# A change to a kernel

A Trainium2 kernel in raw Bass. Each change is traced through the code before it is run; then its result is given, and at the end why.

## The inputs

From the reference program:

~~~python
D_MODEL = 1024
BATCH = 1
SEQ = 512
DEPTH = 1
N_META = 16
ATT_HEADS = 8
ATT_KV_HEADS = 2
ATT_HEAD_DIM = 64
ATT_REP = ATT_HEADS // ATT_KV_HEADS
WINDOW = 128
BLOCK = 128
GLA_HEADS = 4
GLA_DK = 64
GLA_DV = 128
GLA_RANK = 16
GLA_TAU = 16.0
GLA_CHUNK = 64
N_DIR = 2
ATT_WIDTH = ATT_HEADS * ATT_HEAD_DIM
ATT_KV_WIDTH = ATT_KV_HEADS * ATT_HEAD_DIM
GLA_QK_WIDTH = GLA_HEADS * GLA_DK
GLA_WIDTH = GLA_HEADS * GLA_DV
MIX_WIDTH = ATT_WIDTH + GLA_WIDTH
PROJ_WIDTHS = (ATT_WIDTH, ATT_KV_WIDTH, ATT_KV_WIDTH, GLA_QK_WIDTH, GLA_QK_WIDTH, GLA_WIDTH, GLA_WIDTH, N_DIR * GLA_RANK)
IN_WIDTH = sum(PROJ_WIDTHS)
SPLIT_POINTS = tuple(int(v) for v in np.cumsum(PROJ_WIDTHS)[:-1])
D_FF = 2816
LN_EPS = 1e-5
DN_ALPHA = (2.0 * DEPTH) ** 0.25
DN_BETA = (8.0 * DEPTH) ** -0.25
kernel_name = "hymba_swa_gla_macaron_deepnorm_encoder"
_drawn_inputs = setup_inputs
def setup_inputs(seed: int = 0) -> dict:
    key = jax.random.key(seed)
    ks = jax.random.split(key, 24)
    nrm = jax.random.normal
    f32 = jnp.float32
    def gain(k, shape):
        return 1.0 + 0.02 * nrm(k, shape, f32)
    def small(k, shape, s=0.02):
        return s * nrm(k, shape, f32)
    return {
        'x': nrm(ks[0], (BATCH, SEQ, D_MODEL), f32),
        'meta_tokens': nrm(ks[1], (N_META, D_MODEL), f32),
        'ln_in_g': gain(ks[2], (D_MODEL,)),
        'ln_in_b': small(ks[3], (D_MODEL,)),
        'ffn1_ln_g': gain(ks[4], (DEPTH, D_MODEL)),
        'ffn1_ln_b': small(ks[5], (DEPTH, D_MODEL)),
        'ffn1_w_gate': nrm(ks[6], (DEPTH, D_MODEL, D_FF), f32) * D_MODEL ** -0.5,
        'ffn1_w_up': nrm(ks[7], (DEPTH, D_MODEL, D_FF), f32) * D_MODEL ** -0.5,
        'ffn1_w_down': nrm(ks[8], (DEPTH, D_FF, D_MODEL), f32) * (D_FF ** -0.5 * DN_BETA),
        'w_in': nrm(ks[9], (DEPTH, D_MODEL, IN_WIDTH), f32) * D_MODEL ** -0.5,
        'attn_sink': small(ks[10], (DEPTH, ATT_HEADS), 0.5),
        'gla_gate_w2': nrm(ks[11], (DEPTH, N_DIR, GLA_RANK, GLA_QK_WIDTH), f32) * GLA_RANK ** -0.5,
        'gla_gate_b': small(ks[12], (DEPTH, N_DIR, GLA_QK_WIDTH), 0.1),
        'gla_norm_g': gain(ks[13], (DEPTH, GLA_DV)),
        'w_out': nrm(ks[14], (DEPTH, MIX_WIDTH, D_MODEL), f32) * (MIX_WIDTH ** -0.5 * DN_BETA),
        'mix_ln_g': gain(ks[15], (DEPTH, D_MODEL)),
        'mix_ln_b': small(ks[16], (DEPTH, D_MODEL)),
        'ffn2_w_gate': nrm(ks[17], (DEPTH, D_MODEL, D_FF), f32) * D_MODEL ** -0.5,
        'ffn2_w_up': nrm(ks[18], (DEPTH, D_MODEL, D_FF), f32) * D_MODEL ** -0.5,
        'ffn2_w_down': nrm(ks[19], (DEPTH, D_FF, D_MODEL), f32) * (D_FF ** -0.5 * DN_BETA),
        'ffn2_ln_g': gain(ks[20], (DEPTH, D_MODEL)),
        'ffn2_ln_b': small(ks[21], (DEPTH, D_MODEL)),
    }
def setup_inputs(seed=0):
    import zlib
    import numpy as np
    out = dict(_drawn_inputs(seed))
    spreads = {}
    factors = {'attn_sink': 25.626,
     'gla_gate_b': 6.229,
     'gla_norm_g': 23.912,
     'mix_ln_g': 2.828,
     'mix_ln_b': 2.817,
     'ffn2_ln_g': 8.71,
     'ffn2_ln_b': 8.111}
    for name, (base, spread) in spreads.items():
        noise = np.random.default_rng([zlib.crc32(name.encode()), seed]).standard_normal(out[name].shape)
        drawn = base * np.exp(spread * noise) if base else spread * noise
        out[name] = __import__('jax').numpy.asarray(drawn.astype(out[name].dtype))
    for name, factor in factors.items():
        out[name] = (out[name] * factor).astype(out[name].dtype)
    return out
~~~

## The kernel

This version passes the check below. Parts that the changes do not touch are left out, as marked.

~~~python
import itertools
from contextlib import ExitStack
import numpy as np
import concourse.bass as bass
from concourse import mybir
F32 = mybir.dt.float32
F16 = mybir.dt.float16
I32 = mybir.dt.int32
ALU = mybir.AluOpType
ACT = mybir.ActivationFunctionType
AX = mybir.AxisListType
LARGEST = bass.bass_isa.ReduceOp.max
P = 128
D_MODEL, SEQ, N_META = 1024, 512, 16
T = SEQ + N_META
HALF = T // 2
KD = D_MODEL // P
D_FF = 2816
KF = D_FF // P
HEADS, GROUPS, DH = 8, 2, 64
REP = HEADS // GROUPS
WINDOW = BLOCK = 128
NB = SEQ // BLOCK
G_HEADS, DK, DV, RANK, TAU = 4, 64, 128, 16, 16.0
N_DIR = 2
PAIRS = G_HEADS * DK // P
CH = 88
NCH = T // CH
MID = CH // 2
EPS = 1e-5
ALPHA = 2.0 ** 0.25
NEG = -1e30
EXP_LIMIT = 40.0 * TAU
SINK_COL = N_META
KEYS = T + 1
S_MID = N_META + 1 + 3 * BLOCK
S_END = N_META + 1 + 2 * BLOCK
C_G = [0, 16, 32, 48]
C_B = [8, 24, 40, 56]
C_NORM = 64
C_GATE = 65
C_SINK = 69
N_PAR = C_SINK + HEADS
N_GU, N_DN = KF, KD
IN_COLS = [N_DIR * RANK + 2 * P] + [2 * P] * 8
N_IN, N_OUT = len(IN_COLS), KD // 2
GU = [0, N_GU + N_DN + N_IN + N_OUT]
DN = [GU[0] + N_GU, GU[1] + N_GU]
IN0 = DN[0] + N_DN
OUT0 = IN0 + N_IN
GU_COLS = 2 * KD * P
DN_COLS = KF * P
OUT_COLS = KD * 2 * P
SLOT = DN_COLS
N_CONST = 5
N_TOK = SEQ // P
PRODUCTS = ((0, 0), (1, 0), (0, 1))
EXP_MASK = 0x7F800000
# ... lines 59 to 67 stand in the diff
LN_DONE = {1: 0, 2: 2 * KD, 3: 3 * KD}
X_DONE = {0: 0, 1: KD, 2: 3 * KD}
HID, HID_B, MIX = [0, 3], [1, 4], 2
N_FOUND = 5
N_XF = XF_FOUND + N_FOUND
# ... lines 73 to 80 stand in the diff
def slopes():
    return [2.0 ** (-8.0 * (i + 1) / HEADS) for i in range(HEADS)]
def build(nc, x_in, meta_in, params, rel_in, head_in, ident_in, masks_in, reset_in, w2_in,
          gate, up, down, w_in, w_out, out):
    with ExitStack() as ctx:
        def sb(name, shape, dt=F32):
            return ctx.enter_context(nc.sbuf_tensor(name, shape, dt))
        def sem(name):
            return ctx.enter_context(nc.semaphore(name))
        PS = ctx.enter_context(nc.psum_tensor("PS", [P, 8, 512], F32))
        H = sb("H", [P, KD, T])
        X = sb("X", [P, KD, T])
        xs = sb("xs", [P, 2, KD, T], F16)
        stage = sb("stage", [P, 2, SLOT])
        wsp = sb("wsp", [P, 2, 2, SLOT], F16)
        big = sb("big", [P, (KF + 2) * T])
        hid = big[:, :].rearrange("p (m t) -> p m t", m=KF + 2)
        hid_s = big[:, :].bitcast(F16).rearrange("p (m s t) -> p m s t", m=KF + 2, s=2)
        tmp_a = sb("tmp_a", [P, 2, T])
        tmp_b = sb("tmp_b", [P, 2, T])
        stats = sb("stats", [P, 2, T])
        std, rstd = stats[:, 0, :], stats[:, 1, :]
        cmax = sb("cmax", [P, 2])
        call = sb("call", [P, 2])
        cexp = sb("cexp", [P, 2], I32)
        cneg = sb("cneg", [P, 2], I32)
        wscale = sb("wscale", [P, 2])
        winv = sb("winv", [P, 2])
        oscale = sb("oscale", [P, 2])
        oscale_b = sb("oscale_b", [P, 2])
        bmax = sb("bmax", [P, 6])
        ball = sb("ball", [P, 6])
        bound = sb("bound", [P, 3])
        bexp = sb("bexp", [P, 3], I32)
        bneg = sb("bneg", [P, 3], I32)
        xscale = sb("xscale", [P, 3])
        xinv = sb("xinv", [P, N_XF])
        par_s = sb("par_s", [P, 48])
        hmax = sb("hmax", [P, KF])
        hm = sb("hm", [P, N_FOUND])
        hall = sb("hall", [P, N_FOUND])
        hexp = sb("hexp", [P, N_FOUND], I32)
        hneg = sb("hneg", [P, N_FOUND], I32)
        hscale = sb("hscale", [P, N_FOUND])
        hinv = sb("hinv", [P, N_FOUND])
        mmax = sb("mmax", [P, G_HEADS + 2])
        mbound = sb("mbound", [P, 4])
        ones = sb("ones", [P, P])
        ones_dv = sb("ones_dv", [P, P])
        eps = sb("eps", [P, 2])
        par = sb("par", [P, N_PAR])
        ident = sb("ident", [P, P])
        masks = sb("masks", [CH, N_DIR, CH])
        reset = sb("reset", [P, T])
# ... lines 135 to 146 left out
        pools = {"big": [big, 0, (KF + 2) * T], "arena": [arena, 0, 9616],
# ... lines 148 to 248 left out
        silu_ready = sem("silu_ready")
# ... lines 250 to 273 left out
        hid_done = sem("hid_done")
# ... lines 275 to 349 left out
        def unit_keys(n):
            blocks = [b for b in (n - 1, n, n + 1) if 0 <= b < NB]
            lo, hi = SINK_COL + 1 + BLOCK * blocks[0], SINK_COL + 1 + BLOCK * (blocks[-1] + 1)
            runs = [(0, hi)] if blocks[0] == 0 else [(0, SINK_COL + 1), (lo, hi)]
# ... lines 354 to 358 left out
        def unit_cols(u):
            return sum(hi - lo for lo, hi in unit_keys(UNITS[u][0])[0])
# ... lines 361 to 388 left out
        def _(sp):
            def load_gu(f, m, slot):
                sp.dma_start(stage[:, slot, 0:KD * P], gate[f][m]).then_inc(w_loaded[slot], 16)
                sp.dma_start(stage[:, slot, KD * P:GU_COLS], up[f][m]).then_inc(w_loaded[slot], 16)
# ... lines 393 to 401 left out
            for f in range(2):
                for m in range(2):
                    if f:
                        sp.wait_ge(w_ready, GU[f] + m - 1)
                        load_gu(f, m, (GU[f] + m) % 2)
                with sp.Fori(0, (N_GU - 2) // 2) as i:
                    for t in range(2):
                        sp.wait_ge(w_ready, GU[f] + 1 + t + 2 * i)
                        load_gu(f, 2 * i + 2 + t, (GU[f] + t) % 2)
                for n, q in enumerate(DN_ORDER):
                    sp.wait_ge(w_ready, DN[f] + n - 1)
                    load_halves(down[f][q], (DN[f] + n) % 2, DN_COLS)
# ... lines 414 to 426 left out
        def _(pe):
# ... lines 428 to 475 left out
            def gu_tile(c, slot, m, s, f, first=False):
                pe.wait_ge(w_ready, c + 1)
                pe.wait_ge(hid_done, KF * f + m + 1)
# ... lines 479 to 502 left out
            def down_tile(f, q, h=None, between=None):
# ... lines 504 to 508 left out
                for k in range(KF):
                    if between is not None and k == between[0]:
                        between[1]()
                    if k == KF_A:
                        mm.then_inc(res_ready, 1)
                        if q < 2:
                            pe.wait_ge(hid_done, 2 + KF * (f + 1))
                    if q == 0:
                        pe.wait_ge(hs_ready, KF * f + k + 1)
                    bank = 4 * (k >= KF_A) + (2 * s if h is None else 1 + s)
                    for wp, xp in PRODUCTS:
                        w, x = w_down(f, q, wp)[:, k * P:(k + 1) * P], hid_s[:, k, xp, :]
                        flags = dict(start=k in (0, KF_A) and wp + xp == 0, stop=k + 1 in (KF_A, KF) and xp == 1)
# ... lines 522 to 529 left out
            def ffn(f):
                for m in range(2):
                    gu_tile(GU[f] + m, (GU[f] + m) % 2, m, m, f, first=m == 0)
                with pe.Fori(0, (N_GU - 2) // 2) as i:
                    for t in range(2):
                        gu_tile(GU[f] + 2 + t + 2 * i, (GU[f] + t) % 2, 2 * i + 2 + t, t, f)
                pe.wait_ge(hid_done, 2 + KF * (f + 1) - 1)
# ... lines 537 to 541 left out
                down_tile(f, 7, 0, (KF - 3, lambda: sum_tiles(L, 0)))
                down_tile(f, 5, 1, (5, lambda: mean(L, 0)))
                down_tile(f, 6, 1, (6, lambda: square_sums(L, 0)))
                down_tile(f, 7, 1, (KF - 3, lambda: sum_tiles(L, 1)))
# ... lines 546 to 587 left out
            def proj_half(n, part):
# ... lines 589 to 593 left out
                elif kind == "av":
                    pe.wait_ge(proj_done, n + 2)
                    for t in range(2 * part, 2 * part + 2):
                        lo = N_META + BLOCK * t
                        mm = proj_products(n, PS[:, 0, P * t:P * (t + 1)], (P, lo, lo + BLOCK), True)
# ... lines 599 to 664 left out
            def outputs(j, c):
# ... lines 666 to 674 left out
                for a in range(2):
# ... lines 676 to 680 left out
                    for d in dirs:
                        step = c if d == 0 else NCH - 1 - c
                        mm = nc.tensor.matmul(dst, state[j][rows, d, step, :], chunk(q_ex[j][rows, d, :], c),
# ... lines 684 to 780 left out
            def att_scores(u):
# ... lines 782 to 788 left out
                for g in range(GROUPS):
# ... lines 790 to 793 left out
                    for lo, hi in runs:
                        mm = nc.tensor.matmul(dst[:, col:col + hi - lo], q, kT[rows, lo:hi], start=True, stop=True)
                        col += hi - lo
                mm.then_inc(s_ready, 1)
            def att_transposes(u):
                n, j = UNITS[u]
                _, blocks = unit_keys(n)
                for g in range(GROUPS):
# ... lines 802 to 810 left out
                    for b, lo in enumerate([0] + [SINK_COL + 1 + BLOCK * b for b in range(len(blocks))]):
                        mm = nc.tensor.transpose(PS[:, 4 + i % 3, b * P:(b + 1) * P], p[:, lo:lo + P], ident[:, :])
# ... lines 813 to 880 left out
        def _(act):
# ... lines 882 to 904 left out
            def start_tokens():
# ... lines 906 to 920 left out
                split_hi(0, 0, GU_COLS)
# ... lines 922 to 925 left out
                for k in range(KD):
                    if k == 5:
                        split_hi(GU[0] + 1, 1, GU_COLS)
                    x = PS[:, 4 + k % 4, 0:SEQ]
                    act.wait_ge(tok_turned, k + 1)
                    nc.scalar.activation(xs[:, 0, k, N_META:T], x, ACT.Identity, scale=par_s[:, C_G[0] + k:C_G[0] + k + 1],
                                         bias=par_s[:, C_B[0] + k:C_B[0] + k + 1]).then_inc(x_hi, 1)
                    if k % 2 == 0:
                        nc.scalar.activation(H[:, k, N_META:T], x, ACT.Identity, scale=par[:, C_G[0] + k:C_G[0] + k + 1],
                                             bias=par[:, C_B[0] + k:C_B[0] + k + 1]).then_inc(h_in, 1)
            def layer_norm(L, chunk=None):
                nc.scalar.activation(warm[:, L + 1:L + 2], eps[:, 1:2], ACT.Sqrt).then_inc(warmed, 1)
                for h in range(2):
                    for k in range(KD):
                        square(L, h, k)
                    act.wait_ge(sq_added, sq_before(L, h + 1) if h == 0 else sq_before(L, 1) + KD)
                    nc.scalar.activation(std[:, token_half(L, h)], PS[:, ln_bank(L, 1, h), 0:ln_width(L)], ACT.Sqrt,
                                         bias=eps[:, 1:2]).then_inc(std_ready, 1)
                t = ln_cols(L)
                for k in range(KD):
                    if chunk is not None and k == KD // 2:
                        split_hi(*chunk)
                    x = X[:, k, t]
                    act.wait_ge(normed, ln_late(L, k) + 1)
                    if L < 3:
                        nc.scalar.activation(xs[:, 0, k, t], x, ACT.Identity, scale=par_s[:, C_G[L] + k:C_G[L] + k + 1],
                                             bias=par_s[:, C_B[L] + k:C_B[L] + k + 1]).then_inc(x_hi, 1)
                    nc.scalar.activation(H[:, k, t], x, ACT.Identity, scale=par[:, C_G[L] + k:C_G[L] + k + 1],
                                         bias=par[:, C_B[L] + k:C_B[L] + k + 1]).then_inc(h_ready, 1)
            def layer_norm_half(L, h):
                if h == 0:
                    nc.scalar.activation(warm[:, L + 1:L + 2], eps[:, 1:2], ACT.Sqrt).then_inc(warmed, 1)
                for k in range(KD):
                    square(L, h, k)
                act.wait_ge(sq_added, sq_before(L, h + 1) if h == 0 else sq_before(L, 1) + KD)
                nc.scalar.activation(std[:, token_half(L, h)], PS[:, ln_bank(L, 1, h), 0:ln_width(L)], ACT.Sqrt,
                                     bias=eps[:, 1:2]).then_inc(std_ready, 1)
                t = token_half(L, h)
                for k in range(KD):
                    x = X[:, k, t]
                    act.wait_ge(normed, ln_late(L, KD * h + k) + 1)
                    if L < 3:
                        nc.scalar.activation(xs[:, 0, k, t], x, ACT.Identity, scale=par_s[:, C_G[L] + k:C_G[L] + k + 1],
                                             bias=par_s[:, C_B[L] + k:C_B[L] + k + 1]).then_inc(x_hi, 1)
                    nc.scalar.activation(H[:, k, t], x, ACT.Identity, scale=par[:, C_G[L] + k:C_G[L] + k + 1],
                                         bias=par[:, C_B[L] + k:C_B[L] + k + 1]).then_inc(h_ready, 1)
            def split_hi(c, slot, cols):
                act.wait_ge(w_scale, 4 * c + 3)
                nc.scalar.activation(wsp[:, slot, 0, 0:cols], stage[:, slot, 0:cols], ACT.Copy,
                                     scale=wscale[:, slot:slot + 1]).then_inc(w_hi, 1)
            def silu_tile(c, slot, m, s, f):
                act.wait_ge(gu_ready, KF * f + m + 1)
                act.wait_ge(out_scale, c + 1)
                nc.scalar.activation(tokens(f, tmp_a[:, s, :]), acc(f, 4 * s), ACT.Silu,
                                     scale=oscale[:, slot:slot + 1]).then_inc(silu_ready, 1)
            def ffn(f):
                for m in range(2):
                    c = GU[f] + m
# ... lines 984 to 990 stand in the diff
                        silu_tile(c, slot, 2 * i + 2 + t, t, f)
                def hidden_hi(first, last):
                    for m in range(first, last):
                        i = HID[f] if m < KF_A else HID_B[f]
                        if m in (0, KF_A):
                            act.wait_ge(h_step, 4 * i + 3)
                            act.wait_ge(hid_done, 2 + KF * f + (KF_A if m == 0 else KF))
                        if m >= 2:
# ... lines 999 to 1019 stand in the diff
                    if q < N_FULL:
                        act.wait_ge(res_ready_b, N_RES * f + q - 1)
                    act.wait_ge(w_scale, 4 * c + 3)
                    nc.scalar.activation(w_down(f, q, 0), stage[:, c % 2, 0:DN_COLS], ACT.Copy,
                                         scale=wscale[:, c % 2:c % 2 + 1]).then_inc(w_hi, 1)
                if f == 0:
                    for n in range(2):
                        act.wait_ge(res_ready_b, N_FULL - n)
                        split_hi(IN0 + n, (IN0 + n) % 2, KD * IN_COLS[n])
                for h in range(2):
                    layer_norm_half(2 * f + 1, h)
            def proj_out(n):
                kind, i, c, _ = TILES[n]
                bank = EARLY[n] if n < 4 else 2 * (n % 2) if n < GG else n % 2
                slot = (IN0 + c) % 2
                back = oscale[:, slot:slot + 1]
                def out(dst, src, func=ACT.Copy):
                    return nc.scalar.activation(dst, src, func, scale=back[0:src.shape[0]])
                act.wait_ge(proj_ready, n + 1)
                act.wait_ge(out_scale, IN0 + c + 1)
                if kind == "z":
                    last = out(halves(zT), pair(bank, Z))
                elif kind == "g":
                    last = out(sg[:, i, N_META:T], PS[:, bank, 0:SEQ], ACT.Silu)
                elif kind == "gv":
                    last = out(gv[:, i % NCH, 2 * P * (i // NCH):2 * P * (i // NCH + 1)], PS[0:CH, bank, 0:2 * P])
                elif kind == "aq":
                    act.wait_ge(q_scale, i + 1)
                    back = qscale[:, i:i + 1]
                    last = out(qT[:, i, N_META:T], PS[:, bank, 0:SEQ])
                elif kind == "ak":
                    out(kT[:, 0:N_META], PS[:, 1, 0:N_META])
                    out(kT[:, N_META + 1:HALF + 1], PS[:, 1, N_META:HALF])
                    last = out(kT[:, HALF + 1:KEYS], PS[:, 0, 0:HALF])
                elif kind == "av":
                    out(av[:, 1:NB + 1, :], PS[:, 0, :].rearrange("p (t n) -> p t n", n=P))
                    last = out(av[0:N_META, 0, :], PS[0:N_META, 1, 0:P])
                else:
                    last = out(halves({"gq": gqT, "gk": gkT}[kind][:, i, :]), pair(bank))
                last.then_inc(proj_done, 1)
            def gates_abs(q):
                act.wait_ge(gate_ready, q + 1)
                bank = 6 if q == 1 else 4
                nc.scalar.activation(halves(tmp_a[:, q % 2, :]), pair(bank), ACT.Abs,
                                     bias=par[:, C_GATE + gate_col(q):C_GATE + gate_col(q) + 1]).then_inc(gate_abs, 1)
            def gates_ln(j, between=None):
                ln = tmp_a[:, :, :].rearrange("p a t -> p (a t)")
                act.wait_ge(gate_abs, N_DIR * (j + 1))
                nc.scalar.activation(ln, ln, ACT.Exp, scale=-1.0).then_inc(gate_exp, 1)
                if between is not None:
                    proj_out(between)
                act.wait_ge(gate_exp, j + 1)
                nc.scalar.activation(ln, ln, ACT.Ln, bias=1.0).then_inc(gate_ln, 1)
            def decays(j, d):
# ... lines 1074 to 1098 left out
            def projection_hi(i):
                split_hi(IN0 + i, (IN0 + i) % 2, KD * 2 * P)
            def mixer_projections():
# ... lines 1102 to 1166 left out
                split_hi(OUT0, OUT0 % 2, OUT_COLS)
# ... lines 1168 to 1231 left out
            for n in range(N_OUT):
# ... lines 1233 to 1235 left out
                split_hi(c, c % 2, OUT_COLS if n < N_OUT - 1 else GU_COLS)
            layer_norm(2, (GU[1] + 1, (GU[1] + 1) % 2, GU_COLS))
            ffn(1)
        @block.vector
        def _(dve):
# ... lines 1241 to 1269 left out
            def half_norm(L, h, first, last):
                t = token_half(L, h)
                def lo(k):
# ... lines 1273 to 1276 left out
                for k in range(first, last):
                    dve.wait_ge(centred, ln_step(L, h, k) + 1)
                    nc.vector.tensor_tensor(X[:, k, t], X[:, k, t], rstd[:, t], ALU.mult).then_inc(normed, 1)
                    if k >= 2 and L < 3:
                        lo(k - 2)
                if last == KD and L < 3:
                    lo(KD - 2)
                    lo(KD - 1)
            def layer_norm(L, chunk):
                for h in range(2):
                    centre(L, h)
                c = GU[1] + 1
                chunk_max(c, c % 2, c // 2, KD * 2 * P)
# ... lines 1290 to 1298 left out
                chunk_scale(*chunk)
# ... lines 1300 to 1318 left out
            def chunk_max(c, slot, half_c, cols, tile=None, f=0):
                one = slice(slot, slot + 1)
                if tile is not None:
                    dve.wait_ge(hid_done, 2 + KF * f + tile + 1)
                dve.wait_ge(w_loaded[slot], 32 * half_c + 32)
                nc.vector.tensor_reduce(cmax[:, one], stage[:, slot, 0:cols], AX.X, ALU.max,
                                        apply_absolute_value=True).then_inc(w_max, 1)
                if tile is not None:
                    hidden_max(f, tile)
            def split(c, slot, cols, xf=None, used=None):
                chunk_scale(c, slot, xf, used)
                chunk_lo(c, slot, cols)
            def chunk_scale(c, slot, xf=None, used=None):
                one = slice(slot, slot + 1)
                dve.wait_ge(w_all, c + 1)
                scale_of(call[:, one], cexp[:, one], cneg[:, one], wscale[:, one], winv[:, one], w_scale, 4 * c)
                if used is not None:
                    dve.wait_ge(proj_done, used)
                if xf is not None:
                    out_scale_of(c, slot, xf)
            def chunk_lo(c, slot, cols):
                one = slice(slot, slot + 1)
                dve.wait_ge(w_hi, c + 1)
                nc.vector.scalar_tensor_tensor(wsp[:, slot, 1, 0:cols], stage[:, slot, 0:cols], wscale[:, one],
                                               wsp[:, slot, 0, 0:cols], ALU.mult, ALU.subtract).then_inc(w_ready, 1)
# ... lines 1344 to 1347 left out
            def hidden_tile(m, slot, s, f):
                dve.wait_ge(silu_ready, KF * f + m + 1)
                nc.vector.scalar_tensor_tensor(tokens(f, hid[:, m + 2, :]), acc(f, 4 * s + 2), oscale[:, slot:slot + 1],
                                               tokens(f, tmp_a[:, s, :]), ALU.mult, ALU.mult).then_inc(hid_done, 1)
            def down_residual(f, q, h=None):
                L = 2 * f + 1
                i = q if h != 1 else q + N_DN - N_FULL
                s = i % 2
                dve.wait_ge(out_scale, DN[f] + DN_AT[q] + 1)
                dve.wait_ge(out_scale_b, N_DN * f + DN_AT[q] + 1)
                def part(ap):
                    return tokens(f, ap) if h is None else ap[:, token_half(L, h)]
                def sums(bank):
                    return acc(f, bank) if h is None else PS[:, bank, 0:ln_width(L)]
                bank = 2 * s if h is None else 1 + s
                dve.wait_ge(res_ready, RES[L] + i + 1)
                nc.vector.scalar_tensor_tensor(part(X[:, q, :]), sums(bank), dscale[:, q:q + 1], part(H[:, q, :]),
                                               ALU.mult, ALU.add).then_inc(res_a, 1)
                dve.wait_ge(res_a, N_RES * f + i + 1)
                dve.wait_ge(res_ready_b, N_RES * f + i + 1)
                nc.vector.scalar_tensor_tensor(part(X[:, q, :]), sums(4 + bank), dscale_b[:, q:q + 1], part(X[:, q, :]),
                                               ALU.mult, ALU.add).then_inc(res_done, 1)
                if h is None and q:
                    add_tile(L, q)
                elif h is not None and q < KD - 1:
                    add_half(L, q, h)
            def residual_tile(n, s, slot):
                dve.wait_ge(res_ready, RES[2] + n + 1)
                scale = oscale[:, slot:slot + 1]
                if n < KD - 1:
                    nc.vector.scalar_tensor_tensor(tokens(1, X[:, n, :]), acc(1, 2 * s), scale, tokens(1, H[:, n, :]),
                                                   ALU.mult, ALU.add).then_inc(res_done, 1)
                    if n:
                        add_tile(2, n)
                    return
                for h in range(2):
                    t = token_half(2, h)
                    nc.vector.scalar_tensor_tensor(X[:, n, t], acc_half(1, 2 * s, h), scale, H[:, n, t],
                                                   ALU.mult, ALU.add).then_inc(res_half if h == 0 else res_done, 1)
            def back_scale(i, share):
                one = slice(i, i + 1)
                dve.wait_ge(h_all, i + 1)
                scale_of(hall[:, one], hexp[:, one], hneg[:, one], hscale[:, one], hinv[:, one], h_step, 4 * i)
                dve.wait_ge(h_step, 4 * i + 4)
                nc.vector.tensor_scalar(xinv[:, XF_FOUND + i:XF_FOUND + i + 1], hinv[:, one], share, None, ALU.mult).then_inc(xf_done, 1)
            def ffn(f):
                def step(m):
                    c = GU[f] + m
                    last = m == KF - 1
                    cols = DN_COLS if last else GU_COLS
                    if m:
                        chunk_max(c + 1, (c + 1) % 2, (c + 1) // 2, cols, m - 1, f)
                        split(c + 1, (c + 1) % 2, cols, None if last else XF_GU[f])
                    else:
                        chunk_lo(c + 1, (c + 1) % 2, cols)
                    hidden_tile(m, c % 2, m % 2, f)
                def largest_hidden(i, first, last, reductions):
                    dve.wait_ge(h_max, (KF + 2) * f + last + reductions)
                    nc.vector.tensor_reduce(hm[:, i:i + 1], hmax[:, first:last], AX.X, ALU.max).then_inc(h_max, 1)
                def written_max(m):
                    dve.wait_ge(hid_done, 2 + KF * f + m + 1)
                    hidden_max(f, m)
                def hidden_lo(first, last):
                    for m in range(first, last):
                        i = HID[f] if m < KF_A else HID_B[f]
                        dve.wait_ge(hs_hi, KF * f + m + 1)
                        t = ln_cols(2 * f)
                        nc.vector.scalar_tensor_tensor(hid_s[:, m, 1, t], hid[:, m + 2, t], hscale[:, i:i + 1], hid_s[:, m, 0, t],
# ... lines 1416 to 1459 stand in the diff
                    c, q = DN[f] + n, DN_ORDER[n]
                    dve.wait_ge(w_scale, 4 * c + 4)
                    nc.vector.tensor_tensor(dscale[:, q:q + 1], winv[:, c % 2:c % 2 + 1],
                                            xinv[:, XF_FOUND + HID[f]:XF_FOUND + HID[f] + 1], ALU.mult).then_inc(out_scale, 1)
                    nc.vector.tensor_tensor(dscale_b[:, q:q + 1], winv[:, c % 2:c % 2 + 1],
                                            xinv[:, XF_FOUND + HID_B[f]:XF_FOUND + HID_B[f] + 1], ALU.mult).then_inc(out_scale_b, 1)
                def next_max(n):
                    c = DN[f] + n
                    if n < N_DN:
                        chunk_max(c, c % 2, c // 2, DN_COLS)
                    elif f == 0:
                        chunk_max(c, c % 2, c // 2, KD * IN_COLS[n - N_DN])
                def next_scale(n):
                    c = DN[f] + n
                    if n < N_DN:
                        chunk_scale(c, c % 2)
                        down_scales(n)
                    elif f == 0:
                        chunk_scale(c, c % 2, (XF_IN, XF_INQ)[n - N_DN])
                def next_lo(n):
                    c = DN[f] + n
                    if n < N_DN:
                        q = DN_ORDER[n]
                        dve.wait_ge(w_hi, c + 1)
                        nc.vector.scalar_tensor_tensor(w_down(f, q, 1), stage[:, c % 2, 0:DN_COLS], wscale[:, c % 2:c % 2 + 1],
                                                       w_down(f, q, 0), ALU.mult, ALU.subtract).then_inc(w_ready, 1)
                    elif f == 0:
                        chunk_lo(c, c % 2, KD * IN_COLS[n - N_DN])
# ... lines 1488 to 1520 stand in the diff
                down_residual(f, 7, 0)
                L = 2 * f + 1
                centre(L, 0)
                fold_squares(L)
                down_residual(f, 5, 1)
                half_rstd(L, 0)
                half_norm(L, 0, 0, 4)
                down_residual(f, 6, 1)
                half_norm(L, 0, 4, KD)
                down_residual(f, 7, 1)
                centre(L, 1)
                half_rstd(L, 1)
                half_norm(L, 1, 0, KD)
            def gate_floor(q):
                d = GATES[q][1]
                bank = 6 if q == 1 else 4
                dve.wait_ge(gate_abs, q + 1)
                if q >= 2:
                    dve.wait_ge(dec_exp, 4 * (d + 1))
                nc.vector.tensor_scalar(halves(tmp_b[:, d, :]), pair(bank), par[:, C_GATE + gate_col(q):C_GATE + gate_col(q) + 1],
                                        0.0, ALU.add, ALU.min).then_inc(gate_min, 1)
            def gates(q):
                j, d = GATES[q]
                v = V[:, j, d, :]
                lg = tmp_b[:, d, :]
                dve.wait_ge(gate_min, q + 1)
                dve.wait_ge(gate_ln, j + 1)
                nc.vector.tensor_tensor(lg, lg, tmp_a[:, d, :], ALU.subtract).then_inc(log_gate, 1)
                dve.wait_ge(log_gate, q + 1)
                nc.vector.tensor_tensor_scan(v, reset[:, :], lg, 0.0, ALU.mult, ALU.add).then_inc(scanned, 1)
                dve.wait_ge(scanned, q + 1)
                nc.vector.tensor_copy(B_end[:, q, :], v.rearrange("p (c t) -> p c t", c=NCH)[:, :, CH - 1]).then_inc(ends_done, 1)
                if d == 1:
                    dve.wait_ge(ends_done, q + 1)
                    nc.vector.tensor_tensor(v, v, lg, ALU.subtract).then_inc(decay_done, 1)
            def exponents(j, d):
                q = N_DIR * j + d
                if d:
                    dve.wait_ge(decay_done, j + 1)
                else:
                    dve.wait_ge(ends_done, q + 1)
                v = V[:, j, d, :].rearrange("p (c t) -> p c t", c=NCH)
                a = tmp_a[:, d, :].rearrange("p (c t) -> p c t", c=NCH)
                b = tmp_b[:, d, :].rearrange("p (c t) -> p c t", c=NCH)
                nc.vector.tensor_tensor(b, B_end[:, q, :].unsqueeze(2).to_broadcast([P, NCH, CH]), v,
                                        ALU.subtract).then_inc(rel_b, 1)
                nc.vector.tensor_tensor(a, v, v[:, :, MID:MID + 1].to_broadcast([P, NCH, CH]),
                                        ALU.subtract).then_inc(rel_a, 1)
                dve.wait_ge(rel_a, q + 1)
                nc.vector.tensor_scalar(tmp_a[:, d, :], tmp_a[:, d, :], -EXP_LIMIT, EXP_LIMIT,
                                        ALU.max, ALU.min).then_inc(clamped, 1)
            def decayed_outer(j, d):
                q = N_DIR * j + d
# ... lines 1574 to 1612 left out
            def projection_max(i):
                chunk_max(IN0 + i, (IN0 + i) % 2, (IN0 + i) // 2, KD * 2 * P)
            def projection_scale(i):
                c = IN0 + i
                if i == N_IN:
                    chunk_scale(c, c % 2)
                    return
                chunk_scale(c, c % 2, XF_INQ if i in (1, 6, 7) else XF_IN, 2 + LAST_OF[i - 2] + 1)
# ... lines 1621 to 1625 left out
            def projection_lo(i):
                chunk_lo(IN0 + i, (IN0 + i) % 2, KD * 2 * P)
# ... lines 1628 to 1727 left out
            def norm_step(n):
                h, step = divmod(n, NORM_STEPS)
                o, rms = gO[:, h, N_META:T], o_rms[h // 2][:, h % 2, N_META:T]
                if step == 0:
                    dve.wait_ge(o_sq, h + 1)
                    nc.vector.tensor_tensor(o, o, sg[:, h, N_META:T], ALU.mult).then_inc(o_gated, 1)
                elif step < 5:
                    dve.wait_ge(o_std, h + 1)
                    q = rms[:, (step - 1) * (SEQ // 4):step * (SEQ // 4)]
# ... lines 1737 to 1846 left out
            chunk_max(0, 0, 0, GU_COLS)
# ... lines 1848 to 1850 left out
            chunk_scale(0, 0, XF_GU[0])
            meta_affine()
            tok_norm(2)
            chunk_lo(0, 0, GU_COLS)
# ... lines 1855 to 1858 left out
            for k in range(KD):
                tok_affine(k)
                tok_lo(k)
                if k == 1:
                    chunk_max(1, 1, 0, GU_COLS)
                if k == 3:
                    chunk_scale(1, 1, XF_GU[0])
# ... lines 1866 to 1888 left out
            for n in range(N_OUT):
# ... lines 1890 to 1892 left out
                cols = GU_COLS if last else OUT_COLS
                chunk_max(c + 1, (c + 1) % 2, (c + 1) // 2, cols)
                chunk_scale(c + 1, (c + 1) % 2, XF_GU[1] if last else None)
                if not last:
                    chunk_lo(c + 1, (c + 1) % 2, cols)
                dve.wait_ge(out_scale, c + 1)
                for t in range(2):
                    if last and t:
                        chunk_lo(c + 1, (c + 1) % 2, cols)
                    residual_tile(2 * n + t, t, c % 2)
            layer_norm(2, (GU[1] + 1, (GU[1] + 1) % 2, XF_GU[1]))
            ffn(1)
        @block.gpsimd
        def _(pool):
# ... lines 1907 to 1924 left out
            for f in range(2):
                for c in range(0 if f == 0 else OUT0 + 1, DN[f] + 2):
                    over_all(c)
                    if c == GU[f] + KF_A + 1:
                        over_all_h(HID[f], (KF + 2) * f + KF_A + 1)
                over_all_h(HID_B[f], (KF + 2) * (f + 1))
# ... lines 1931 to 2002 left out
~~~

## The check

Each version is built for the chip and then run in the instruction-level simulator with its race detector on. The run must end, and the outputs must be finite and agree with the reference within bounds. A version can fail by a data race, a semaphore race, a deadlock, NaN or inf, wrong values, a read of memory that it has not written, or a refusal by the build. The simulator fills memory that was never written with NaN and refuses most reads of bytes that still belong to an earlier tile.

## Change 1, to the kernel above

~~~diff
--- before.py
+++ after.py
@@ -59,9 +59,9 @@
 EXP_ONE = float(1 << 23)
 EXP_TOP = 14
 XF_GU, XF_IN, XF_INQ, XF_FOUND = [0, 2], 1, 3, 4
-KF_A = KF - 3
+KF_A = KF - 6
 N_FULL = 5
-DN_ORDER = [0, 1, 2, 5, 3, 6, 4, 7]
+DN_ORDER = [0, 1, 2, 5, 3, 4, 6, 7]
 DN_AT = [DN_ORDER.index(q) for q in range(N_DN)]
 N_RES = 2 * N_DN - N_FULL
 RES = {1: 0, 2: N_RES, 3: N_RES + KD}
@@ -73,8 +73,6 @@
 N_SUM = KD - 2
 SQ_DONE = {1: 0, 2: KD + 1, 3: 3 * KD + 1}
 SUMS = {1: 0, 2: KD, 3: KD + N_SUM}
-HI_STEPS = [5, 7, 11, 15]
-LO_STEPS = [3, 5, 5, 9, 9, 15]
 NORM_SUMS = [0, 2]
 NORM_STEPS = 6
 B_STEPS = 9
@@ -984,7 +982,7 @@
                     if m:
                         split_hi(c + 1, (c + 1) % 2, GU_COLS)
                     silu_tile(c, c % 2, m, m, f)
-                with act.Fori(0, (N_GU - 6) // 2) as i:
+                with act.Fori(0, (KF_A - 2) // 2) as i:
                     for t in range(2):
                         c, slot = GU[f] + 2 + t + 2 * i, (GU[f] + t) % 2
                         split_hi(c + 1, 1 - slot, GU_COLS)
@@ -999,21 +997,36 @@
                             act.wait_ge(hs_ready, KF * f + m - 1)
                         nc.scalar.activation(hid_s[:, m, 0, ln_cols(2 * f)], hid[:, m + 2, ln_cols(2 * f)], ACT.Copy,
                                              scale=hscale[:, i:i + 1]).then_inc(hs_hi, 1)
-                c = GU[f] + KF - 4
-                split_hi(c + 1, (c + 1) % 2, GU_COLS)
-                silu_tile(c, c % 2, KF - 4, 0, f)
-                split_hi(c + 2, c % 2, GU_COLS)
-                hidden_hi(0, HI_STEPS[0])
-                silu_tile(c + 1, (c + 1) % 2, KF - 3, 1, f)
-                split_hi(c + 3, (c + 1) % 2, GU_COLS)
-                hidden_hi(HI_STEPS[0], HI_STEPS[1])
-                silu_tile(c + 2, c % 2, KF - 2, 0, f)
-                split_hi(c + 4, c % 2, DN_COLS)
-                hidden_hi(HI_STEPS[1], HI_STEPS[2])
-                silu_tile(c + 3, (c + 1) % 2, KF - 1, 1, f)
-                hidden_hi(HI_STEPS[2], HI_STEPS[3])
-                split_hi(c + 5, (c + 1) % 2, DN_COLS)
-                hidden_hi(HI_STEPS[3], KF)
+                def chunk_hi(m):
+                    c = GU[f] + m
+                    split_hi(c, c % 2, GU_COLS if m < KF else DN_COLS)
+                def silu(m):
+                    c = GU[f] + m
+                    silu_tile(c, c % 2, m, m % 2, f)
+                chunk_hi(17)
+                silu(16)
+                hidden_hi(0, 2)
+                chunk_hi(18)
+                hidden_hi(2, 4)
+                silu(17)
+                hidden_hi(4, 5)
+                chunk_hi(19)
+                hidden_hi(5, 7)
+                silu(18)
+                hidden_hi(7, 8)
+                chunk_hi(20)
+                hidden_hi(8, 10)
+                silu(19)
+                hidden_hi(10, 11)
+                chunk_hi(21)
+                hidden_hi(11, 13)
+                silu(20)
+                hidden_hi(13, 14)
+                chunk_hi(KF)
+                hidden_hi(14, KF_A)
+                silu(21)
+                chunk_hi(KF + 1)
+                hidden_hi(KF_A, KF)
                 for n in range(2, N_DN):
                     q = DN_ORDER[n]
                     c = DN[f] + n
@@ -1416,44 +1429,55 @@
                                                        ALU.mult, ALU.subtract).then_inc(hs_ready, 1)
                 step(0)
                 step(1)
-                with dve.Fori(0, (N_GU - 6) // 2) as i:
+                with dve.Fori(0, (KF_A - 2) // 2) as i:
                     for t in range(2):
                         m, c, slot = 2 + t + 2 * i, GU[f] + 2 + t + 2 * i, (GU[f] + t) % 2
                         chunk_max(c + 1, 1 - slot, (GU[f] + t + 3) // 2 + i, GU_COLS, m - 1, f)
                         split(c + 1, 1 - slot, GU_COLS, XF_GU[f])
                         hidden_tile(m, slot, t, f)
-                step(KF - 4)
-                m, c = KF - 3, GU[f] + KF - 3
-                slot, other = c % 2, (c + 1) % 2
-                chunk_max(c + 1, other, (c + 1) // 2, GU_COLS, m - 1, f)
+                def next_chunk_max(m):
+                    c = GU[f] + m
+                    if m < KF:
+                        chunk_max(c, c % 2, c // 2, GU_COLS, m - 2, f)
+                    else:
+                        chunk_max(c, c % 2, c // 2, DN_COLS)
+                def next_chunk_scale(m):
+                    c = GU[f] + m
+                    chunk_scale(c, c % 2, XF_GU[f] if m < KF else None)
+                def next_chunk_lo(m):
+                    c = GU[f] + m
+                    chunk_lo(c, c % 2, GU_COLS if m < KF else DN_COLS)
+                def hidden(m):
+                    hidden_tile(m, (GU[f] + m) % 2, m % 2, f)
+                next_chunk_max(17)
                 largest_hidden(HID[f], 0, KF_A, 0)
-                chunk_scale(c + 1, other, XF_GU[f])
+                next_chunk_scale(17)
                 back_scale(HID[f], 0.5 / ALPHA)
-                chunk_lo(c + 1, other, GU_COLS)
-                chunk_max(c + 2, slot, (c + 2) // 2, GU_COLS)
-                hidden_lo(0, LO_STEPS[0])
-                hidden_tile(m, slot, 1, f)
-                chunk_scale(c + 2, slot, XF_GU[f])
-                written_max(m)
-                hidden_lo(LO_STEPS[0], LO_STEPS[1])
-                chunk_lo(c + 2, slot, GU_COLS)
-                chunk_max(c + 3, other, (c + 3) // 2, DN_COLS)
-                hidden_lo(LO_STEPS[1], LO_STEPS[2])
-                hidden_tile(m + 1, other, 0, f)
-                chunk_scale(c + 3, other)
-                written_max(m + 1)
-                hidden_lo(LO_STEPS[2], LO_STEPS[3])
-                chunk_lo(c + 3, other, DN_COLS)
-                chunk_max(c + 4, slot, (c + 4) // 2, DN_COLS)
-                hidden_lo(LO_STEPS[3], LO_STEPS[4])
-                hidden_tile(m + 2, slot, 1, f)
-                chunk_scale(c + 4, slot)
-                written_max(m + 2)
+                next_chunk_lo(17)
+                hidden(16)
+                for m in range(18, KF):
+                    lo = 3 * (m - 18)
+                    next_chunk_max(m)
+                    hidden_lo(lo, lo + 1)
+                    next_chunk_scale(m)
+                    hidden_lo(lo + 1, lo + 3)
+                    next_chunk_lo(m)
+                    if m + 1 == KF:
+                        next_chunk_max(KF)
+                    hidden(m - 1)
+                written_max(KF - 2)
+                next_chunk_scale(KF)
+                hidden_lo(12, 14)
+                next_chunk_lo(KF)
+                hidden_lo(14, 15)
+                next_chunk_max(KF + 1)
+                hidden(KF - 1)
+                written_max(KF - 1)
                 largest_hidden(HID_B[f], KF_A, KF, 1)
-                hidden_lo(LO_STEPS[4], LO_STEPS[5])
-                chunk_lo(c + 4, slot, DN_COLS)
-                hidden_lo(LO_STEPS[5], KF_A)
+                next_chunk_scale(KF + 1)
+                hidden_lo(15, KF_A)
                 back_scale(HID_B[f], 0.5 / ALPHA)
+                next_chunk_lo(KF + 1)
                 hidden_lo(KF_A, KF)
                 dve.wait_ge(xf_done, HID_B[f] + 1)
                 def down_scales(n):
@@ -1488,33 +1512,33 @@
                 for n in range(2):
                     down_scales(n)
                 next_max(2)
+                next_scale(2)
                 next_max(3)
-                next_scale(2)
+                next_lo(2)
                 next_scale(3)
                 down_residual(f, 0)
-                next_lo(2)
                 next_lo(3)
+                down_residual(f, 1)
                 next_max(4)
+                next_scale(4)
                 next_max(5)
-                next_scale(4)
+                next_lo(4)
                 next_scale(5)
-                down_residual(f, 1)
-                next_lo(4)
+                down_residual(f, 2)
                 next_lo(5)
                 next_max(6)
                 next_scale(6)
-                down_residual(f, 2)
+                next_lo(6)
+                down_residual(f, 3)
                 next_max(7)
                 next_scale(7)
-                next_lo(6)
                 next_lo(7)
-                down_residual(f, 3)
                 next_max(8)
-                next_max(9)
                 next_scale(8)
-                next_scale(9)
                 down_residual(f, 4)
                 next_lo(8)
+                next_max(9)
+                next_scale(9)
                 down_residual(f, 5, 0)
                 next_lo(9)
                 down_residual(f, 6, 0)
~~~

### Trace

1. Hunks in order.
 - Constants: `KF_A` goes from 19 to 16, and `DN_ORDER` (with `DN_AT`) from `...3,6,4,7` to `...3,4,6,7`. `HI_STEPS` and `LO_STEPS` are removed.
 - ScalarE loop: 8 trips become 7.
 - ScalarE tail: explicit `chunk_hi`, `silu`, `hidden_hi` sequence. It touches `wsp`, `tmp_a`, `hid_s`, `w_hi`, `silu_ready`, `hs_hi`.
 - VectorE loop 8 to 7 trips, with a new tail. It touches `cmax`, `wscale`, `oscale`, `hmax`, `hm`, `hid_s`, `w_ready`, `h_max`, `hid_done`, `hs_ready`.
 - Down phase: `next_max/scale/lo` and `down_residual` are reordered.

2. Loop bounds. `(KF_A - 2) // 2` = 7, so m = 2..15. First trip: chunk 3, hidden 2. Middle trip (i=3, t=0): m=8, chunk 9, `hidden_max(7)`. Last: m=15, chunk 16, `hidden_max(14)`. ScalarE likewise splits through 16 and runs silu through 15. Both tails start at chunk 17 and tile 16, so nothing is skipped or repeated. For f=1, `GU[1]`=43 is odd; `c % 2` gives the weight slot and `m % 2` the `tmp_a`/bank slot, as in the loop.

3. `h_max` count. `next_chunk_max(17)` passes tile 15, making 16 maxima. `largest_hidden(HID[f], 0, KF_A, 0)` waits 24f+16 and raises it to 17. GpSimd waits `(KF + 2) * f + KF_A + 1` = 24f+17, after `over_all(GU+17)`, whose maximum is issued earlier. Next come tiles 16..19 from chunks 18..21, then `written_max(20)` and `written_max(21)`: 23. The B reduction waits 24f+23 and gives 24f+24, which GpSimd awaits after `over_all(DN+1)`; chunk 23's maximum precedes it. The counts close.

4. Does the tail deadlock between VectorE and ScalarE? `hidden_lo(m)` needs hi(m); hi(m) needs lo(m-2) through `hs_ready >= KF*f + m - 1`; `chunk_hi(c)` needs scale(c); lo of chunk c needs its hi.
 - Start: scale 17, back scale A, lo 17 after `chunk_hi(17)`; hidden 16 after silu 16.
 - m=18: lo 0 needs hi 0, done after silu 16. Scale 18 frees `chunk_hi(18)`, then hi 2 (lo 0) and hi 3 (lo 1). VectorE's lo 1, lo 2, chunk lo 18 follow, then hidden 17 after silu 17.
 - m=19: lo 3; scale 19; lo 4 needs hi 4, issued before `chunk_hi(19)`; lo 5 needs hi 5 after it; hi 6 needs lo 4. Silu 18 follows.
 - m=20: lo 6, scale 20, lo 7 and 8; ScalarE has hi 7, chunk 20, hi 8, hi 9 with lo 5, 6, 7 present.
 - m=21: lo 9, scale 21, lo 10 and 11; ScalarE has hi 10, chunk 21, hi 11, hi 12 needing lo 8, 9, 10. Chunk 22's load waits `w_ready >= DN-1`, met by chunk 20's lo. Hidden 20 follows silu 20.
 - End: scale 22; lo 12, then lo 13 needs hi 13, which needs lo 11. `chunk_hi(22)`, hi 14 (lo 12), hi 15 (lo 13), silu 21. Chunk 23's load needs chunk 21's lo, present. After hidden 21 come reduction B, scale 23, lo 15, back scale B, chunk lo 23, then hi/lo 16..21.
 No cycle.

5. Is `hid_s` written over live values? `hid_s[:, m]` occupies the bytes of `hid[:, m]`, which is tile m-2. lo(m-2) is its last reader and the `hs_ready` wait orders it. The A maxima finish before scale A exists. Hi 18 overwrites tile 16, whose B maximum precedes `h_step` 4*HID_B+3. Tile 16 itself is written at index 18, where no split yet stands. ScalarE reads A tiles after `hid_done >= 2+KF*f+16` and B tiles after all 22. Closed.

6. Slot reuse. `chunk_hi(m)` overwrites `wsp` of chunk m-2 and always follows silu(m-2), which waited `gu_ready`: 17 after 15, 18 after 16, 22 after 20, 23 after 21. `next_chunk_scale(m)` rewrites `oscale` and `wscale` after hidden(m-2) and lo(m-2); hidden(m-2) waited `silu_ready`, so ScalarE's reads are over. `tmp_a` is guarded by `gu_tile`'s `hid_done` wait. The VectorE read of a fresh `oscale` is covered: silu waited `out_scale`. The Trainium skill's VectorE page warns that the DRAIN does not protect a same-engine read-after-write; here semaphores do.

7. TensorE accumulation at 16. The A group is k=0..15 and B is 16..21, with `start` at 0 and 16 and `stop` at 15 and 21, in banks four apart. `res_ready` is attached to k=15's last product. For q<2 the wait for the last hidden tile stands at k=16, before banks 4..7 are written. The Trainium skill's PSUM page says a start clears a whole bank's bits, so is `sum_tiles`, now inside B at k=19 rather than at the boundary, harmful? For tile (7,0), A and B use banks 2 and 6. Previously its result had to survive B in bank 6 until `mean` in the next tile, so a bank shared with B is implausible; `ln_bank` is left out. Its inputs come from residual (6,0), ahead of residual (7,0) on VectorE, so no cycle is visible.

8. Down order. q=4 is now n=5 and q=6 is n=6; SP, ScalarE and VectorE all derive q from `DN_ORDER`. `w_down` is left out. The wait `res_ready_b >= q-1` for q<5 fits only reuse of tile q-2's halves: q=4 waits for tile 2. q=6 now follows a stronger wait than before.

9. Down phase by hand. lo(2) waits for ScalarE, which waits for tile 0 on TensorE; tile 0 has its weights, all `hs_ready` and free banks, so moving lo(2) ahead of residual 0 is safe. Max 3 needs chunk 1's lo. lo(3) is q=5, without a tile wait. Residual 1; max 4 (lo 2 done), scale 4, max 5 (lo 3 done). lo(4), q=3, waits for tile 1, complete. Residual 2 needs tile 2, whose weights are n=2 and banks were freed by residual 0. lo(5), q=4, waits for tile 2. Max 6 needs lo 4; lo(6) is q=6. Residual 3 needs n=4 and residual 1. Max 7 needs lo 5; lo(7).

10. Late part. Max 8 and scale 8, then residual 4, which needs `out_scale` DN+6; scale 5 is issued. Its TensorE tile needs lo 5 and residual 2. lo(8) waits on ScalarE's `res_ready_b >= 5`, tile 4 finished. Max 9 needs lo 7; scale 9; residual (5,0) with `DN_AT`=3; lo(9). Residuals (6,0) and (7,0) need DN+7 and DN+8, both raised. `w_ready`, `w_hi`, `w_max` and `out_scale` still rise in chunk order. For n≥8 with f=1 every helper is empty. `winv` of chunks 0 and 1 is read by `down_scales` before scale 2 and 3 rewrite it.

11. Numerics: the split into 16 and 6 tiles has its own maximum, scale and back factor (`dscale`, `dscale_b`), selected by the same `KF_A` on all engines. No value changes beyond rounding.

12. Weighing. No fault was found. The riskiest new accesses are the `hidden_hi` writes over earlier tiles, closed by `act.wait_ge(hs_ready, KF * f + m - 1)`, and `sum_tiles` inside group B, whose bank is not printed. The remaining risk is in unseen users of `KF_A`, `DN_AT` or the removed step lists. The forecast is a pass.

Verdict before the run: it passes the check (chance of passing: 88 in 100).

### Result

The version passed the check. It also gave the right result on a Trainium2 chip.

## Why change 1 passed

A near version failed with a data race:

~~~text
RaceCondition: Single-core race (core 0)
WRITE(big) without proper synchronization with prior op WRITE(big) which is DVE instruction #257, but this WRITE is only synchronized with DVE instructions through #254.
[cut]
~~~

From that version to this one:

~~~diff
--- before.py
+++ after.py
@@ -1463,7 +1463,7 @@
                     hidden_lo(lo + 1, lo + 3)
                     next_chunk_lo(m)
+                    if m + 1 == KF:
+                        next_chunk_max(KF)
                     hidden(m - 1)
-                next_chunk_max(KF)
-                hidden(KF - 2)
                 written_max(KF - 2)
                 next_chunk_scale(KF)
~~~

The most fragile place is the VectorE tail, where each hidden tile must be written exactly once. `hidden(16)` stands before the loop. `hidden(m - 1)` for m = 18..21 writes tiles 17 to 20, and `hidden(KF - 1)` writes tile 21. Nothing repeats, so each `hid_done` increment stands for one tile.

The near version kept the same loop but followed it with `next_chunk_max(KF)` and `hidden(KF - 2)`. The loop's last trip had already issued `hidden(20)`, so `hid[:, 22]` was written twice by VectorE. The second call's `silu_ready` wait was already met, and it does not wait for the first write. The message reports exactly this kind of pair: a WRITE(big) against DVE instruction #257, synchronized only through #254. It does not name the second instruction, so the pairing is likely rather than stated. `hid_done` would also have risen once too often.

The passing version puts `next_chunk_max(KF)` under `if m + 1 == KF:` and drops the extra call. The rule comes from the message: between two VectorE instructions, a second write to the same bytes needs a wait or an explicit drain that covers the first. The skill's VectorE page warns of same-engine read-after-write. The version also gave the right result on the chip.

The trace in hindsight. The forecast was right. Step 4 decided most of it by walking both queues through the tail, and step 3 recounted `h_max` to 23 before reduction B. The once-per-tile count was not made explicit for the tail: step 4 names hidden 16, 17, 20 and 21 in passing, and step 2 says "nothing is skipped or repeated" only of the loop and its hand-over. Step 12 named other accesses as the riskiest. Step 7 rested on left-out `ln_bank` ("implausible") and step 8 on left-out `w_down`. The pass shows that those placements did no harm on the runs made.

To carry over. When a loop with `hidden(m - 1)` replaces unrolled calls, list the tile written by every call before, in and after the loop, and check that each tile appears once, since a repeat is an unordered second write and an extra `hid_done`.
